# A change to a kernel

A Trainium2 kernel in raw Bass. Each change is traced through the code before it is run; then its result is given, and at the end why.

## The inputs

From the reference program:

~~~python
D_MODEL = 1024
BATCH = 1
SEQ = 1024
DEPTH = 2
CTX_LEN = 256
GRID_W = 64
WIN_HEADS = 8
WIN_KV_HEADS = 2
WIN_GROUP = WIN_HEADS // WIN_KV_HEADS
WIN_HEAD_DIM = 64
WINDOW = 128
BAND_BLOCK = 128
MLA_HEADS = 8
MLA_Q_RANK = 384
MLA_KV_RANK = 256
MLA_NOPE_DIM = 64
MLA_ROPE_DIM = 32
MLA_V_DIM = 64
QUERY_BLOCK = 128
N_EXPERTS = 16
CAPACITY_FACTOR = 2
EXPERT_FF = 1024
ROPE_THETA = 10000.0
LN_EPS = 1e-5
RMS_EPS = 1e-6
NEG_INF = -1e30
ALPHA = (2 * DEPTH) ** 0.25
BETA = (8 * DEPTH) ** -0.25
N_BRANCH = 2
WIN_Q_W = WIN_HEADS * WIN_HEAD_DIM
WIN_KV_W = WIN_KV_HEADS * WIN_HEAD_DIM
MLA_OUT_W = MLA_HEADS * MLA_V_DIM
WIN_SCALE = WIN_HEAD_DIM ** -0.5
MLA_SCALE = (MLA_NOPE_DIM + MLA_ROPE_DIM) ** -0.5
KEY_SIZES = [WIN_KV_W, WIN_KV_W, MLA_KV_RANK, MLA_ROPE_DIM]
QUERY_SIZES = [WIN_Q_W, MLA_Q_RANK, N_BRANCH * D_MODEL]
KEY_COLS = sum(KEY_SIZES)
IN_COLS = KEY_COLS + sum(QUERY_SIZES)
kernel_name = "hybrid_dit_gqa_mla_ecmoe"
_drawn_inputs = setup_inputs
def setup_inputs(seed: int = 0) -> dict:
    key = jax.random.key(seed)
    ks = jax.random.split(key, 24)
    f32 = jnp.float32
    L, D = DEPTH, D_MODEL
    def nrm(k, shape, scale):
        return jax.random.normal(k, shape, f32) * scale
    def gain(k, shape):
        return 1.0 + 0.02 * jax.random.normal(k, shape, f32)
    return {
        "x": nrm(ks[0], (BATCH, SEQ, D), 1.0),
        "c": nrm(ks[1], (BATCH, D), 1.0),
        "ctx": nrm(ks[2], (BATCH, CTX_LEN, D), 1.0),
        "c_ctx": nrm(ks[3], (D,), 1.0),
        "w_ada": nrm(ks[4], (L, D, 6 * D), 0.5 * D ** -0.5),
        "b_ada": nrm(ks[5], (L, 6 * D), 0.02),
        "w_in": nrm(ks[6], (L, D, IN_COLS), D ** -0.5),
        "attn_sink": nrm(ks[7], (L, WIN_HEADS), 0.5),
        "mla_q_norm": gain(ks[8], (L, MLA_Q_RANK)),
        "mla_kv_norm": gain(ks[9], (L, MLA_KV_RANK)),
        "w_uq": nrm(ks[10], (L, MLA_Q_RANK, MLA_HEADS * (MLA_NOPE_DIM + MLA_ROPE_DIM)), MLA_Q_RANK ** -0.5),
        "w_ukv": nrm(ks[11], (L, MLA_KV_RANK, MLA_HEADS * (MLA_NOPE_DIM + MLA_V_DIM)), MLA_KV_RANK ** -0.5),
        "w_oa": nrm(ks[12], (L, WIN_Q_W, D), WIN_Q_W ** -0.5),
        "w_ob": nrm(ks[13], (L, MLA_OUT_W, D), MLA_OUT_W ** -0.5),
        "w_out": nrm(ks[14], (L, D, D), BETA * D ** -0.5),
        "ln1_g": gain(ks[15], (L, D)),
        "ln1_b": nrm(ks[16], (L, D), 0.02),
        "w_router": nrm(ks[17], (L, D, N_EXPERTS), D ** -0.5),
        "w_exp_gate": nrm(ks[18], (L, N_EXPERTS, D, EXPERT_FF), D ** -0.5),
        "w_exp_up": nrm(ks[19], (L, N_EXPERTS, D, EXPERT_FF), D ** -0.5),
        "w_exp_down": nrm(ks[20], (L, N_EXPERTS, EXPERT_FF, D), BETA * EXPERT_FF ** -0.5),
        "ln2_g": gain(ks[21], (L, D)),
        "ln2_b": nrm(ks[22], (L, D), 0.02),
    }
def setup_inputs(seed=0):
    import zlib
    import numpy as np
    out = dict(_drawn_inputs(seed))
    spreads = {}
    factors = {'ctx': 8.0,
     'c_ctx': 4.205,
     'b_ada': 8.0,
     'attn_sink': 64.0,
     'mla_q_norm': 8.0,
     'mla_kv_norm': 8.0,
     'w_uq': 8.0,
     'w_oa': 2.807,
     'w_ob': 2.815}
    for name, (base, spread) in spreads.items():
        noise = np.random.default_rng([zlib.crc32(name.encode()), seed]).standard_normal(out[name].shape)
        drawn = base * np.exp(spread * noise) if base else spread * noise
        out[name] = __import__('jax').numpy.asarray(drawn.astype(out[name].dtype))
    for name, factor in factors.items():
        out[name] = (out[name] * factor).astype(out[name].dtype)
    return out
~~~

## The kernel

This version passes the check below. Parts that the changes do not touch are left out, as marked.

~~~python
from contextlib import ExitStack
import concourse.bass as bass
import numpy as np
from concourse import mybir
F32 = mybir.dt.float32
U32 = mybir.dt.uint32
ALU = mybir.AluOpType
ACT = mybir.ActivationFunctionType
AX = mybir.AxisListType
P = 128
D = 1024
KD = D // P
CTX, SEQ = 256, 1024
TOK = CTX + SEQ
TC, TT = CTX // P, TOK // P
DEPTH = 2
GRID_W = 64
WH, WKV, WD = 8, 2, 64
MH, NOPE, ROPE, MV = 8, 64, 32, 64
QR, KVR = 384, 256
MQ = NOPE + ROPE
# ... lines 22 to 26 left out
WSCALE = float(WD ** -0.5)
MSCALE = float(MQ ** -0.5)
C_KA, C_CKV, C_KR, C_QA, C_CQ, C_G = 0, 256, 512, 544, 1056, 1440
def ds(i, n):
    return slice(i, i + n) if isinstance(i, int) else bass.ds(i, n)
class Sems:
    def __init__(self, sems, before=None):
        self.sems, self.before = sems, before or {}
# ... lines 35 to 63 left out
def build(nc, a, out):
    with ExitStack() as ctx:
# ... lines 66 to 76 left out
        PS = ctx.enter_context(nc.psum_tensor("PS", [P, 8, 512], F32))
# ... lines 78 to 87 left out
        gcol = at(336, DEPTH, 5)
        epsc = at(346, 2)
        sinks = at(352, DEPTH, 2, WH)
        stat = at(384, 96)
        ones1 = at(480, 2)
        R = 512
# ... lines 94 to 111 left out
        w_uq = at(R + 11520, 3, MH * MQ)
# ... lines 113 to 115 left out
        rW = at(R + 17920, 10, WD)
        rC = at(R + 18560, 10, WD)
        latn = at(R + 19200, KVR + QR)
        latTt = at(R + 19840, 5, P)
        ksb = at(R + 20480, MH, MQ)
        qsb = at(R + 21248, MH, MQ)
        qWs = at(R + 22016, 4, P)
        qMs = at(R + 22528, MH, P)
        tmpm = at(R + 23552, 4, ROPE)
        junk = at(R + 23680, QR)
# ... lines 126 to 129 left out
        kaT = at(O + 15360, TOK + P)
# ... lines 131 to 134 left out
        PM = at(R + 10240, 2, 1280)
        PT = at(R + 12800, 40, P)
        PW = at(R + 17920, 1280)
# ... lines 138 to 240 left out
        def x_rows(l, t):
            if l:
                return xs_d[ds(t * P, P), :]
            if isinstance(t, int) and t < TC:
                return a["ctx"][0, t * P:(t + 1) * P, :]
            return a["x"][0, ds((t - TC) * P, P), :]
        def tiles(eng, body, first=0):
            for t in range(first, TC):
                body(t, t, False)
            with eng.Fori(TC, TT - 1) as t:
                body(t, t, False)
# ... lines 252 to 257 stand in the diff
        def led_pairs(l, eng, lead, body):
            lead(0, None if l == 0 else 0)
            if l == 0:
                body(0, 0, None, 0)
            for i in range(3):
                body(i + 1 - l, TC + i * 2, i, i + 1)
            body(4 - l, TC + 6, 3, None)
# ... lines 265 to 321 left out
        def _(sp):
            def ld(dst, src, sem):
                sp.dma_start(dst, src).then_inc(sem, 16)
# ... lines 325 to 331 left out
            def constants():
                for l in range(DEPTH):
                    with nc.allow_non_contiguous_dma(reason="five short columns"):
                        ld(gcol[:, l, 0:2], a["mla_kv_norm"][l].rearrange("(k p) -> p k", p=P), G["const_in"])
                        ld(gcol[:, l, 2:5], a["mla_q_norm"][l].rearrange("(k p) -> p k", p=P), G["const_in"])
                    ld(sinks[:, l, 0, :], a["attn_sink"][l:l + 1, :].to_broadcast([P, WH]), G["const_in"])
            def proj_weights(l):
                w = a["w_in"][l].rearrange("(k p) n -> p k n", p=P)
                parts = [(2, w_p1, w[:, :, C_KA:C_KR], "wp_in"),
# ... lines 341 to 344 left out
                         (8, w_uq, a["w_uq"][l].rearrange("(k p) n -> p k n", p=P), "wu_in")]
                return parts
            def tables(l):
                ld(tabs, a["rope"].rearrange("(t p) n -> p t n", p=P), L[l]["tab_in"])
            def ada_load(l, c, buf, u):
                cols = ds(c * 512, 512)
                ld(buf, a["w_ada"][l].rearrange("(k p) n -> p k n", p=P)[:, :, cols], G[f"ada_in{u}"])
                ld(adb[0:1, u, :], a["b_ada"][l:l + 1, cols], G[f"ada_in{u}"])
            def ada_store(l, c, u):
                sp.wait_ge(G["rowc"], c + (9 if l else -3))
                sp.nop(nofuse=True)
                for v in range(2):
                    ld(mod_d[l, ds(v * 48 + c * 4, 4), :], adr[v:P:32, u, :], G[f"mod_st{u}"])
            for l in range(DEPTH):
                s = L[l]
                for free, dst, src, sem in proj_weights(l):
                    if l:
                        sp.wait_ge(*L[l - 1]("au", 8 * (E - 1) + free))
                    ld(dst, src, s[sem])
# ... lines 364 to 367 left out
                def keep_x(t):
                    sp.wait_ge(*L[0]("g2", t + 1))
                    ld(xs_d[ds(t * P, P), :], xb, L[0]["out_st"])
                if l:
                    keep_x(0)
                def q_tile(t0, u):
                    ld(qMt[0:MQ, u].rearrange("p a b -> p (a b)"), qM_d[ds(t0 + u, 1)].rearrange("o p n -> (o p) n"), s[f"q_in{u}"])
                    ld(qWt[:, u].rearrange("p a b -> p (a b)"), qW_d[ds(t0 + u, 1)].rearrange("o p n -> (o p) n"), s[f"q_in{u}"])
                def step(t, n, last):
# ... lines 377 to 384 stand in the diff
                            ld(mask[:, u, P:], a["wmask"], s["m_in"])
                            ld(mask[:, u, 0:P], a["wmask"][:, 512:640], s["m_in"])
                    sp.wait_ge(*s("h_a", t + 1))
                    sp.wait_ge(*s("h_d", t + 1))
                    ld(hT_d[:, :, ds(t * P, P)], hts, s["h_st"])
                    if not last and l == 0:
                        sp.wait_ge(*s("xT", 2 * t + 2))
# ... lines 392 to 397 stand in the diff
                    ld(qM_d[ds(t, 1)].rearrange("o p n -> (o p) n"), qMs[0:MQ].rearrange("p a b -> p (a b)"), s["qM_st"])
                tiles(sp, step)
# ... lines 400 to 407 stand in the diff
                    if u == 0:
                        ld(mask[:, 0, 384:512], e, s["mk_in0"])
                    else:
                        ld(mask[:, 1, 0:P], e, s["mk_in1"])
                        ld(mask[:, 1, 640:768], e, s["mk_in1"])
                for u in range(2):
# ... lines 414 to 419 left out
                with sp.Fori(1, 4) as lp:
                    for u in range(2):
                        sp.wait_ge(*s("sM", of(l, lp - 1, 16, 48) + 24 * u + 24))
                        sp.nop(nofuse=True)
                        sp.wait_ge(*s("mxW", (lp - l) * 16 + 8 * u + 8))
                        sp.nop(nofuse=True)
                        q_tile(TC + lp * 2, u)
                        edges(lp, u)
                def weights(i, then=None):
                    for u in range(2):
# ... lines 430 to 433 left out
                        ld(mwt[:, u, 0:8, :], wg[:, :, 0, ds(f * P, P)], s[f"mw_in{u}"])
                        ld(mwt[:, u, 8:16, :], wg[:, :, 1, ds(f * P, P)], s[f"mw_in{u}"])
                        for g in range(2):
                            woa = a["w_oa"][l].rearrange("(g c d) n -> g d c n", g=2, d=WD)[g]
                            ld(mwt[g * WD:(g + 1) * WD, u, 16:20, :], woa[:, :, ds(f * P, P)], s[f"mw_in{u}"])
                        ld(mwt[:, u, 20:24, :], a["w_ob"][l].rearrange("(k p) n -> p k n", p=P)[:, :, ds(f * P, P)], s[f"mw_in{u}"])
# ... lines 440 to 463 left out
                def ring_load(e, c):
                    if c < 8:
                        src, blk = a["w_exp_up" if c % 2 else "w_exp_gate"][l], c // 2
                    else:
                        src, blk = a["w_exp_down"][l], c - 8
# ... lines 469 to 587 left out
        def _(pe):
            def mms(o, pairs_, start=True, stop=True):
                n = len(pairs_)
                for i, (lt, rh) in enumerate(pairs_):
                    m = pe.matmul(o, lt, rh, start=start and i == 0, stop=stop and i == n - 1)
                return m
            def tr(o, i):
                return pe.transpose(o, i, ident)
# ... lines 596 to 609 left out
            for l in range(DEPTH):
                s = L[l]
                def x_transposes(t):
                    if l:
                        pe.wait_ge(*L[0]("g2", t + 1))
                    else:
                        pe.wait_ge(*s("x_in", (t + 1) * 16))
                    for c in range(2):
                        for k in range(4):
                            m = tr(PS[:, 4 + c, k * P:(k + 1) * P], xb[:, (c * 4 + k) * P:(c * 4 + k + 1) * P])
                        m.then_inc(s["xT"], 1)
                x_transposes(0)
                if l == 0:
                    pe.wait_ge(G["silc"], 2)
                    def columns(c):
                        pe.wait_ge(G["adR"], c + 1)
                        return tr(PS[:, 7, c * P:(c + 1) * P], adt[:, c, :])
# ... lines 627 to 632 left out
                    pe.wait_ge(G["mod1"], 1)
                pe.wait_ge(*s("wp_in", 16))
                def step(t, n, last):
                    pe.wait_ge(*s("h_a", t + 1))
                    pe.wait_ge(*s("h_d", t + 1))
                    if not (isinstance(t, int) and t == 0):
# ... lines 639 to 645 stand in the diff
                        pe.wait_ge(*L[0]("ylat", 2 * E))
                    mms(PS[:, 2, q0:416], [(hts[:, k, :], w_p2[:, k, q0:416]) for k in range(KD)]).then_inc(s["p2"], 1)
                    if kv_only:
                        pe.nop(nofuse=True).then_inc(s["p0"], 1)
# ... lines 650 to 666 stand in the diff
                    mms(PS[:, 6, :], [(latTt[:, k, :], w_ukv[:, k, 512:1024]) for k in range(2)]).then_inc(s["ukv"], 1)
                    if not last:
# ... lines 669 to 681 stand in the diff
                    for g in (1, 0):
# ... lines 683 to 688 stand in the diff
                            m = tr(PS[0:MQ, 3 + g, h * P:(h + 1) * P], qsb[:, g * 4 + h, :])
                        m.then_inc(s["tQ"], 1)
                tiles(pe, step)
                pe.wait_ge(*s("kT_cp", 2 * TT))
                pe.wait_ge(*s("qM_cp", 2 * TT))
                pe.wait_ge(*s("qW_cp", TT))
                pe.wait_ge(*s("ka_cp", TT))
                def scores(p, lp, n, part):
# ... lines 697 to 699 left out
                    if part == "W":
# ... lines 701 to 705 left out
                        def rows(g):
                            return slice(g * WD, (g + 1) * WD)
# ... lines 708 to 718 left out
                        def context():
                            free()
                            for g in range(2):
                                pe.matmul(PS[:, b + 2 * g, 0:CTX], qWt[rows(g), u, c, :], kaT[rows(g), 0:CTX], start=True, stop=True).then_inc(s["sW"], 1)
# ... lines 723 to 726 left out
                    def some(i):
# ... lines 728 to 737 left out
                        pe.matmul(PS[:, b + i, 0:cn], qMt[0:MQ, u, h, :], kT[0:MQ, h, i * 512:i * 512 + cn], start=True, stop=True).then_inc(s["sM"], 1)
                    return [lambda i=i: some(i) for i in order]
                def transposes(p, lp, n, part, ahead=False):
                    N = p * 8 + n
                    full = lp is not None
                    src = {"A": PM[:, 0], "W": PW, "B": PM[:, 1]}[part]
# ... lines 744 to 763 left out
                    def some(ci, a0, a1):
# ... lines 765 to 771 left out
                        m.then_inc(s["tr"], 1)
# ... lines 773 to 922 left out
                def logits(t):
                    pe.wait_ge(*s("rt_cp", t - TL[l][0] + 1))
                    b = 6 if kind(t) else 7
                    pe.matmul(PS[:, b, ds(t * E, E)], rts, fold, start=True, stop=True).then_inc(s["lg"], 1)
# ... lines 927 to 1097 left out
        def _(act):
# ... lines 1099 to 1102 left out
            for c in range(4):
                act.wait_ge(G["adS"], c + 1)
                A(adt[:, c, :], PS[:, (0, 1, 2, 6)[c], 0:P], ACT.Copy).then_inc(G["adR"], 1)
            for l in range(DEPTH):
                s = L[l]
                def h_half(t, sem_val=None):
                    v = kind(t)
# ... lines 1110 to 1113 left out
                    for k in range(4):
                        m = A(hts[:, k, :], PS[:, 4, k * P:(k + 1) * P], ACT.Identity,
                              scale=modT[:, l, v, 1, k:k + 1], bias=modT[:, l, v, 0, k:k + 1])
                    m.then_inc(s["h_a"], 1)
                def norm_x(t):
                    q = L[0]
                    act.wait_ge(*q("st2", t + 1))
                    A(stat[:, 24:25], stat[:, 27:28], ACT.Sqrt, bias=epsc[:, 0:1]).then_inc(q["sq2"], 1)
                    act.wait_ge(*q("rs2", t + 1))
                    A(o2[:, 0, :], z2[:, 1 if isinstance(t, int) and t == 1 else 0, :], ACT.Identity, scale=stat[:, 12:13], bias=stat[:, 13:14]).then_inc(q["n2"], 1)
                act.wait_ge(G["mod1"], 1 + 2 * l)
                act.wait_ge(G["bars"], 1)
                if l:
                    norm_x(0)
                h_half(0)
                act.wait_ge(G["bars"], 3)
                def step(t, n, last):
# ... lines 1131 to 1148 stand in the diff
                    m.then_inc(s["latc_a"], 1)
                    if not last:
                        h_half(t + 1)
                    for i, g in enumerate((1, 0)):
                        act.wait_ge(*s("ukv", 2 * t + i + 1))
                        if i == 0 and not (isinstance(t, int) and t == 0):
                            act.wait_ge(*s("tK", 2 * t))
                        src = PS[:, 5 + g, :].rearrange("p (h c) -> p h c", h=4)
# ... lines 1157 to 1166 stand in the diff
                tiles(act, step)
                def expo(p, lp, n, part):
                    N, st, b = p * 8 + n, stat_at(n), score_set(part, n)
                    full = lp is not None
                    if part == "W":
                        nk = 640 if full else CTX
                        for g in range(2):
                            act.wait_ge(*s("mxW", 2 * N + 1 + g))
                            A(PW[:, g * nk:(g + 1) * nk], PW[:, g * nk:(g + 1) * nk], ACT.Exp, bias=stat[:, st["negW"] + g:st["negW"] + g + 1],
                              accum_out=stat[:, st["sums"] + g:st["sums"] + g + 1]).then_inc(s["pW"], 1)
                        act.wait_ge(*s("es", N + 1))
                        A(stat[:, st["tot"]:st["tot"] + 2], stat[:, st["es"]:st["es"] + 2], ACT.Exp).then_inc(s["tot"], 1)
# ... lines 1179 to 1182 left out
                    A(PM[:, g, 0:nk], flat(b)[:, 0:nk], ACT.Exp, bias=stat[:, st["negM"] + g:st["negM"] + g + 1],
                      accum_out=stat[:, st["sums"] + 2 + g:st["sums"] + 3 + g]).then_inc(s["pM"], 1)
                def copy_chunks(p, lp, n, part):
                    full = lp is not None
                    for ci, (a0, a1) in enumerate(chunks(part, full)):
                        if full and ci in ON_DVE[part]:
                            continue
                        act.wait_ge(*s("tr", tr_count(l, lp, n, part, ci)))
                        A(PT[:, place(part, n, a0):place(part, n, a1), :].rearrange("p a b -> p (a b)"), turned(part, n, ci, a1 - a0), ACT.Copy).then_inc(s["pt_a"], 1)
                def rows_sum(p, n):
# ... lines 1193 to 1196 left out
                    A(RT.rearrange("p a b -> p (a b)"), PS[:, out_bank(n), 256:512], ACT.Copy).then_inc(s["rt_o"], 1)
# ... lines 1198 to 1219 left out
                def merge_block(i, u):
# ... lines 1221 to 1223 left out
                    if cx:
# ... lines 1225 to 1227 left out
                        A(adr[:, u, :], PS[:, 2, 0:P], ACT.Copy).then_inc(G["rowc"], 1)
# ... lines 1229 to 1235 left out
                    A(sg[:, 1, :], PS[:, 2, :], ACT.Copy).then_inc(s["sg"], 1)
                    A(sg[:, 0, :], PS[:, 2, :], ACT.Copy).then_inc(s["sg"], 1)
# ... lines 1238 to 1245 left out
                def ln_a(t, last=False):
# ... lines 1247 to 1250 left out
                    A(stat[:, 7:8], stat[:, 9:10], ACT.Sqrt, bias=epsc[:, 0:1]).then_inc(s["lnr"], 1)
                    act.wait_ge(*s("lnb", n + 1))
                    A(xn, zt, ACT.Identity, scale=stat[:, 10:11], bias=stat[:, 11:12]).then_inc(s["lnn"], 1)
# ... lines 1254 to 1257 left out
                def scaled(t):
# ... lines 1259 to 1262 left out
                    A(zs, x1t, ACT.Copy, scale=ALPHA).then_inc(s["z_set"], 1)
                def tr_a(t):
# ... lines 1265 to 1269 left out
                    for k in range(4):
                        m = A(h2t[:, k, :], PS[:, 2, k * P:(k + 1) * P], ACT.Identity,
                              scale=lng[:, v, 0, k:k + 1], bias=lng[:, v, 1, k:k + 1])
                    m.then_inc(s["h2a"], 1)
                def logits_a(t):
                    act.wait_ge(*s("rt", t - TL[l][0] + 1))
                    A(rts, PS[:, 4, 0:P], ACT.Copy).then_inc(s["rt_cp"], 1)
# ... lines 1277 to 1282 left out
                def ada_rows(c, u, nth, b):
                    act.wait_ge(G["ada"], 8 + c + 1)
                    act.wait_ge(G[f"mod_st{u}"], 4 * 32 + 32 * nth)
                    A(adr[:, u, :], PS[:, b, 0:P], ACT.Copy).then_inc(G["rowc"], 1)
# ... lines 1287 to 1290 left out
                A(lnc, PS[:, 7, 0:16] if l else PS[:, 7, 64:80], ACT.Copy).then_inc(G["modT_cp"], 1)
# ... lines 1292 to 1319 left out
                A(cand, PS[:, 2, 0:64], ACT.Copy).then_inc(s["sel_up"], 1)
# ... lines 1321 to 1324 left out
                def rows_a(e):
# ... lines 1326 to 1328 left out
                    for k in range(4):
                        m = A(xgT[:, k, 0:P], PS[:, 0, k * P:(k + 1) * P], ACT.Identity,
                              scale=modT[:, l, 0, 4, k:k + 1], bias=modT[:, l, 0, 3, k:k + 1])
                    if l == 0:
                        act.wait_ge(*s("xgT", 2 * e + 2))
                        for k in range(KD):
                            m = A(xgT[:, k, P:N], PS[:, 2, k * 32:(k + 1) * 32], ACT.Identity,
                                  scale=modT[:, l, 1, 4, k:k + 1], bias=modT[:, l, 1, 3, k:k + 1])
# ... lines 1337 to 1345 left out
                def roots_a(b):
                    r = slice(group(b)[0], group(b)[-1] + 1)
                    A(zroot[:, r], zsq[:, r], ACT.Sqrt, scale=1.0 / D, bias=epsc[:, 0:1]).then_inc(s["sq2"], 1)
                def scaled_a(n):
                    act.wait_ge(*s("rs2", 1 if n < EARLY else 3))
                    A(z_tile(n), z_tile(n), ACT.Identity, scale=zrs[:, n:n + 1], bias=znm[:, n:n + 1]).then_inc(s["n2"], 1)
                def row_roots(slot, n):
                    act.wait_ge(*s("rs2", slot + 2))
                    A(froot[:, slot:slot + n], fvar[:, slot:slot + n], ACT.Sqrt, bias=epsc[:, 0:1]).then_inc(s["sq2"], 1)
                def expert(e, last):
# ... lines 1356 to 1367 left out
                    if l == 0 and isinstance(e, int) and e == 0:
                        act.wait_ge(G["modT"], 2)
                        A(modT[:, 1].rearrange("p v a b -> p (v a b)"), PS[:, 7, 0:96], ACT.Copy).then_inc(G["modT_cp"], 1)
# ... lines 1371 to 1379 left out
                    A(UU[:, 0, :], PS[:, 5, 0:256], ACT.Copy).then_inc(s["sil"], 1)
# ... lines 1381 to 1391 left out
        def _(dve):
# ... lines 1393 to 1397 left out
            dve.memset(epsc[:, 1:2], RMS_EPS).then_inc(G["bars"], 1)
# ... lines 1399 to 1414 left out
            def norm_x(t):
# ... lines 1416 to 1424 left out
                dve.bn_aggr(stat[:, 26:28], stat[:, 32:44]).then_inc(q["st2"], 1)
# ... lines 1426 to 1428 left out
                dve.tensor_scalar(stat[:, 13:14], stat[:, 26:27], stat[:, 12:13], -1.0, ALU.mult, ALU.mult).then_inc(q["rs2"], 1)
# ... lines 1430 to 1436 left out
            def rope(dst, src, table, h, half, tmp):
                w = 4 * half
                C = table[:, 0:w]
                S = table[:, w:2 * w]
                x = src.rearrange("p h (a s n) -> p h a s n", a=2, s=2)
                t = tmp.rearrange("p h (a s n) -> p h a s n", a=2, s=2)
                Sv = S.rearrange("p (a s n) -> p a s n", a=2, s=2)
                TTR(dst, src, C.unsqueeze(1).to_broadcast([P, h, w]), ALU.mult)
                for i in range(2):
                    if h == 1:
                        TTR(t[:, 0, :, i, :], x[:, 0, :, 1 - i, :], Sv[:, :, i, :], ALU.mult)
                    else:
                        TTR(t[:, :, :, i, :], x[:, :, :, 1 - i, :], Sv[:, :, i, :].unsqueeze(1).to_broadcast([P, h, 2, half]), ALU.mult)
                dve.drain()
                return TTR(dst, dst, tmp, ALU.add)
            for l in range(DEPTH):
                s = L[l]
                def zeros():
                    dve.memset(kaT[:, TOK:], 0.0)
                    dve.memset(va[:, TT, :], 0.0)
                    dve.drain()
                def h_half(t):
                    v = kind(t)
# ... lines 1460 to 1463 left out
                    for k in range(4):
                        m = dve.tensor_scalar(hts[:, 4 + k, :], PS[:, 5, k * P:(k + 1) * P], modT[:, l, v, 1, 4 + k:5 + k],
                                              modT[:, l, v, 0, 4 + k:5 + k], ALU.mult, ALU.add)
                    m.then_inc(s["h_d"], 1)
                h_half(0)
                if l == 0:
                    dve.wait_ge(G["const_in"], 16 * 6)
                    for i in range(DEPTH):
                        dve.tensor_scalar(sinks[:, i, 1, :], sinks[:, i, 0, :], -1.0, None, ALU.mult).then_inc(G["bars"], 1)
                def step(t, n, last):
                    tab = tabs[:, ds(t, 1), :].rearrange("p o n -> p (o n)")
                    if l and not last:
                        norm_x(t + 1)
# ... lines 1477 to 1487 stand in the diff
                    if not (isinstance(t, int) and t == 0):
                        dve.wait_ge(*s("tW", t))
                    dve.tensor_copy(va[:, ds(t, 1), :].rearrange("p o n -> p (o n)"), PS[:, 1, P:2 * P])
# ... lines 1491 to 1502 stand in the diff
                        dve.wait_ge(*s("uq", 2 * t + g + 1))
                        src = PS[:, 3 + g, 0:384].rearrange("p (h c) -> p h c", h=4)
                        dve.tensor_copy(qsb[:, g * 4:(g + 1) * 4, 0:NOPE], src[:, :, 0:NOPE])
                        m = rope(qsb[:, g * 4:(g + 1) * 4, NOPE:], src[:, :, NOPE:], tab[:, 128:192], 4, 8, tmpm)
                        dve.drain() if g == 0 else None
# ... lines 1508 to 1515 stand in the diff
                tiles(dve, step)
                dve.wait_ge(*s("m_in", 64))
                def maxima(p, lp, n, part, between):
                    st, b, g = stat_at(n), score_set(part, n), "AB".index(part)
                    neg = stat[:, st["negM"] + g:st["negM"] + g + 1]
                    if lp is None:
# ... lines 1522 to 1532 left out
                def copy_chunk(p, lp, n, part, ci=0):
# ... lines 1534 to 1536 left out
                    dve.wait_ge(*s("tr", tr_count(l, lp, n, part, ci)))
                    dve.tensor_copy(PT[:, place(part, n, a0):place(part, n, a1), :].rearrange("p a b -> p (a b)"), turned(part, n, ci, a1 - a0)).then_inc(s["pt_d"], 1)
                def masked(p, lp, n, prev=None):
# ... lines 1540 to 1546 left out
                    if prev:
                        dve.wait_ge(*s("tr", tr_count(l, *prev, "W", len(chunks("W", prev[0] is not None)) - 1)))
                    for g in range(2):
                        c0 = (0, (896 if full else 1024))[g]
                        m0 = (P, (0 if full else P))[g]
                        dve.nop(nofuse=True)
                        dve.tensor_tensor_reduce(out=PW[:, g * nk:(g + 1) * nk], in0=flat(b)[:, c0:c0 + nk], in1=mask[:, u, m0:m0 + nk],
                                                 scale=WSCALE, scalar=-3.0e38, op0=ALU.add, op1=ALU.max, accum_out=stat[:, 30 + g:31 + g])
                        dve.drain()
                        h = 4 * g + c
                        dve.tensor_scalar(stat[:, st["negW"] + g:st["negW"] + g + 1], stat[:, 30 + g:31 + g], -1.0, sinks[:, l, 1, h:h + 1],
                                          ALU.mult, ALU.min).then_inc(s["mxW"], 1)
                    dve.drain()
                    both = sinks[:, l, 0, :].rearrange("p (g c) -> p g c", g=2)[:, :, c]
                    TTR(stat[:, st["es"]:st["es"] + 2], stat[:, st["negW"]:st["negW"] + 2], both, ALU.add).then_inc(s["es"], 1)
# ... lines 1562 to 1569 left out
                def repeated(n):
                    st = stat_at(n)
                    dve.drain()
                    dve.tensor_copy(rcb.rearrange("p j (g d) -> p (j g) d", g=2), stat[:, st["rc"]:st["rc"] + 4].unsqueeze(2).to_broadcast([P, 4, 64])).then_inc(s["rc"], 1)
                def results(p, t0, n):
                    dve.wait_ge(*s("rt_o", p * 8 + n + 1))
                    TTR(oT[:, :, n % 4, ds((t0 + n // 4) * P, P)], PS[:, out_bank(n), 0:256].rearrange("p (a b) -> p a b", a=2), RT, ALU.mult).then_inc(s["ob"], 1)
# ... lines 1577 to 1612 left out
                def merge_block(f, u, n):
                    cx = 1 - l
                    (a0, an), (b0, bn) = CH[l][-2:]
                    W = mwt[:, u]
# ... lines 1617 to 1683 left out
                def ln_d(t, last=False):
# ... lines 1685 to 1687 left out
                    TTR(zt, PS[:, 0:2, :].rearrange("p b n -> p (b n)"), m2b[:, v, :], ALU.mult).then_inc(s["y_used"], 1)
                    dve.drain()
                    dve.wait_ge(*s("xr_in", (n + 1) * 16))
                    dve.scalar_tensor_tensor(out=zt, in0=xr, scalar=ALPHA, in1=zt, op0=ALU.mult, op1=ALU.add).then_inc(s["zs"], 1)
# ... lines 1692 to 1695 left out
                    dve.bn_aggr(stat[:, 8:10], stat[:, 12:24]).then_inc(s["lnv"], 1)
# ... lines 1697 to 1699 left out
                    dve.tensor_scalar(stat[:, 11:12], stat[:, 8:9], stat[:, 10:11], -1.0, ALU.mult, ALU.mult).then_inc(s["lnb"], 1)
# ... lines 1701 to 1724 left out
                def softmax_a(ts, n0, count, dst, bank):
# ... lines 1726 to 1730 left out
                    TTR(dst, lg, stat[:, n0:n0 + m].unsqueeze(2).to_broadcast([P, m, E]), ALU.subtract).then_inc(s["sm_m"], 1)
# ... lines 1732 to 1745 left out
                def context_step(t):
                    if t == TC + 1:
                        softmax_a(range(TC), 40, TC, affc, 6)
                    if t == TC + 2:
                        softmax_b(affc, TC, 40, 1)
                        TTR(affc, affc, stat[:, 40:40 + TC].unsqueeze(2).to_broadcast([P, TC, E]), ALU.mult).then_inc(s["aff"], 1)
# ... lines 1752 to 1783 left out
                TTR(affp[:, TC:, :].rearrange("p (t h) e -> p h t e", h=2), afft[:, TC:, :].rearrange("p (h t) e -> p h t e", h=2),
                    stat[:, 32:40].rearrange("p (h t) -> p h t", h=2).unsqueeze(3).to_broadcast([P, 2, 4, E]), ALU.mult).then_inc(s["aff"], 1)
# ... lines 1786 to 1879 left out
                def roots_d(b):
# ... lines 1881 to 1884 left out
                    TTR(znm[:, r], zneg[:, r], zrs[:, r], ALU.mult).then_inc(s["rs2"], 1)
                def gain(n):
                    dve.wait_ge(*s("n2", n + 1))
                    TTR(z_tile(n), z_tile(n), gb2[:, 0, :], ALU.mult).then_inc(s["gm"], 1)
# ... lines 1889 to 1908 left out
                def row_scaled(i, r):
                    slot = 2 * i + r
                    dve.scalar_tensor_tensor(out=zrow[i][:, r, :], in0=zrow[i][:, r, :], scalar=frs[:, slot:slot + 1], in1=gbh[:, 1, :],
                                             op0=ALU.mult, op1=ALU.add).then_inc(G["fz"], 1)
                def rows_out(e, last):
# ... lines 1914 to 1929 left out
                    if l == 0:
                        dve.wait_ge(*s("yt", 8 * e + 1))
                        dve.scalar_tensor_tensor(out=Yc, in0=PS[:, 7, 0:256], scalar=affC[:, ds(e, 1)], in1=m5c,
                                                 op0=ALU.mult, op1=ALU.mult).then_inc(s["yctx"], 1)
# ... lines 1934 to 1978 left out
                def expert(e, last):
# ... lines 1980 to 1982 left out
                    for f in range(KD):
                        dve.wait_ge(*s("sil", e * 9 + f + 1))
                        TTR(actT[:, f, 0:N], silb[:, f % 2, 0:N], PS[:, 3 + f % 2, N:2 * N], ALU.mult).then_inc(s["act"], 1)
# ... lines 1986 to 2012 left out
        def _(pool):
# ... lines 2014 to 2018 left out
            for l in range(DEPTH):
                s = L[l]
                tl = TL[l][0]
                pool.wait_ge(*s("kT_cp", 2 * TT))
                pool.wait_ge(*s("qM_cp", 2 * TT))
                pool.wait_ge(*s("qW_cp", TT))
                pool.wait_ge(*s("ka_cp", TT))
# ... lines 2026 to 2028 left out
                def near_keys(lp, u):
                    b = lp * 2 + u + 1
                    pool.tensor_copy(kwm[:, u, CTX:512], kaT[:, ds(b * P, 2 * P)]).then_inc(s["kw"], 1)
                    pool.tensor_copy(kwf[:, u, :], kaT[:, ds((b + 2) * P, P)]).then_inc(s["kw"], 1)
                    pool.tensor_copy(vw[:, u], va[:, ds(b, 3), :]).then_inc(s["kw"], 1)
# ... lines 2034 to 2039 left out
                def take(t):
# ... lines 2041 to 2048 left out
                    for c in range(2):
                        if not (isinstance(n, int) and n == 1):
                            pool.wait_ge(*s("y" if c else "y_mid", n))
                        pool.tensor_copy(mst[:, c * 4:c * 4 + 4, :], mrgT[:, c * 4:c * 4 + 4, ds(t * P, P)]).then_inc(s["mst"], 1)
# ... lines 2053 to 2090 left out
                def bias(n):
# ... lines 2092 to 2137 left out
                if l == 0:
                    pool.wait_ge(*s("sc", 32 * E))
                    with pool.Fori(TC, TT) as t:
                        pool.wait_ge(*s("n2", t))
                        pool.dma_start(z2[:, 0, :], z_d[ds(t * P, P), :]).then_inc(s["z_in0"], 16)
_INS = ["x", "c", "ctx", "c_ctx", "w_ada", "b_ada", "w_in", "attn_sink", "mla_q_norm", "mla_kv_norm", "w_uq", "w_ukv",
        "w_oa", "w_ob", "w_out", "ln1_g", "ln1_b", "w_router", "w_exp_gate", "w_exp_up", "w_exp_down", "ln2_g", "ln2_b"]
def _tables():
# ... lines 2146 to 2157 left out
    rope = np.concatenate([still, lat], 0).astype(np.float32)
# ... lines 2159 to 2183 left out
~~~

## The check

Each version is built for the chip and then run in the instruction-level simulator with its race detector on. The run must end, and the outputs must be finite and agree with the reference within bounds. A version can fail by a data race, a semaphore race, a deadlock, NaN or inf, wrong values, a read of memory that it has not written, or a refusal by the build. The simulator fills memory that was never written with NaN and refuses most reads of bytes that still belong to an earlier tile.

## Change 1, to the kernel above

~~~diff
--- before.py
+++ after.py
@@ -252,6 +252,10 @@
             body(TT - 1, TT - 1, True)
         def kind(t):
             return 1 if isinstance(t, int) and t < TC else 0
+        def keys_only(l, t):
+            return l == DEPTH - 1 and kind(t) == 1
+        def stored(l, t):
+            return 16 * (t - TC if l == DEPTH - 1 else t)
         def mod_bc(l, v, part):
             r = (v * 6 + part) * KD
             return mod_d[l, r:r + KD, :].rearrange("(o k) p -> o (k p)", o=1).to_broadcast([P, D])
@@ -377,8 +381,8 @@
                     if last:
                         if l:
                             sp.wait_ge(*L[0]("g2", TT))
-                        sp.wait_ge(*s("qM_st", 16 * (TT - 1)))
-                        sp.wait_ge(*s("qW_st", 16 * (TT - 1)))
+                        sp.wait_ge(*s("qM_st", stored(l, TT - 1)))
+                        sp.wait_ge(*s("qW_st", stored(l, TT - 1)))
                         for u in range(2):
                             q_tile(TL[l][0], u)
                         for u in range(2):
@@ -392,6 +396,8 @@
                         ld(xb, x_rows(l, t + 1), s["x_in"])
                     if not last and l:
                         keep_x(t + 1)
+                    if keys_only(l, t):
+                        return
                     sp.wait_ge(*s("qW_cp", t + 1))
                     ld(qW_d[ds(t, 1)].rearrange("o p n -> (o p) n"), qWs.rearrange("p a b -> p (a b)"), s["qW_st"])
                     sp.wait_ge(*s("qM_cp", 2 * t + 2))
@@ -400,8 +406,8 @@
                 sp.wait_ge(*s("h_st", 16 * TT))
                 if l:
                     sp.wait_ge(*L[0]("out_st", 16 * TT))
-                sp.wait_ge(*s("qM_st", 16 * TT))
-                sp.wait_ge(*s("qW_st", 16 * TT))
+                sp.wait_ge(*s("qM_st", stored(l, TT)))
+                sp.wait_ge(*s("qW_st", stored(l, TT)))
                 sp.wait_ge(*s("m_in", 64))
                 def edges(lp, u):
                     e = a["edge"][u, ds(lp, 1)].rearrange("o p n -> (o p) n")
@@ -639,7 +645,7 @@
                         pe.wait_ge(*s("norm", t))
                         pe.wait_ge(*s("ka_cp", t))
                     mms(PS[:, 1, :], [(hts[:, k, :], w_p1[:, k, :]) for k in range(KD)]).then_inc(s["p1"], 1)
-                    kv_only = l == DEPTH - 1 and isinstance(t, int) and t < TC
+                    kv_only = keys_only(l, t)
                     q0 = 384 if kv_only else 0
                     pe.wait_ge(*s("wk_in", 16 * 2))
                     if l and isinstance(t, int) and t == 0:
@@ -650,17 +656,22 @@
                     else:
                         pe.wait_ge(*s("wq_in", 16))
                         mms(PS[:, 0, :], [(hts[:, k, :], w_q[:, k, :].rearrange("p (g j d) -> p j g d", g=2, j=4)) for k in range(KD)]).then_inc(s["p0"], 1)
+                    if kv_only:
+                        if t:
+                            pe.wait_ge(*s("kT_cp", 2 * t))
+                        x_transposes(t + 1)
                     pe.wait_ge(*s("norm", t + 1))
                     if not (isinstance(t, int) and t == 0):
                         pe.wait_ge(*s("qW_cp", t))
                         pe.wait_ge(*s("qM_cp", 2 * t))
                         pe.wait_ge(*s("kT_cp", 2 * t))
                     for k in range(2):
-                        tr(PS[:, 7, k * P:(k + 1) * P], latn[:, k * P:(k + 1) * P])
-                    for k in range(1 if kv_only else 3):
-                        m = tr(PS[:, 3, k * P:(k + 1) * P], latn[:, KVR + k * P:KVR + (k + 1) * P])
+                        m = tr(PS[:, 7, k * P:(k + 1) * P], latn[:, k * P:(k + 1) * P])
+                    if not kv_only:
+                        for k in range(3):
+                            m = tr(PS[:, 3, k * P:(k + 1) * P], latn[:, KVR + k * P:KVR + (k + 1) * P])
                     m.then_inc(s["latT"], 1)
-                    if not last:
+                    if not last and not kv_only:
                         x_transposes(t + 1)
                     pe.wait_ge(*s("latc_a", t + 1))
                     pe.wait_ge(*s("wu_in", 16 * 2))
@@ -669,13 +680,16 @@
                         pe.wait_ge(*s("h_d", t + 2))
                         pe.wait_ge(*s("h_a", t + 2))
                     mms(PS[:, 5, :], [(latTt[:, k, :], w_ukv[:, k, 0:512]) for k in range(2)]).then_inc(s["ukv"], 1)
-                    pe.wait_ge(*s("latc_d", t + 1))
-                    for h in range(2):
-                        n = MQ if kv_only else 384
-                        mms(PS[:, 3 + h, 0:n], [(latTt[:, 2 + k, :], w_uq[:, k, h * 384:h * 384 + n]) for k in range(1 if kv_only else 3)]).then_inc(s["uq"], 1)
+                    if kv_only:
+                        pe.nop(nofuse=True).then_inc(s["uq"], 2)
+                    else:
+                        pe.wait_ge(*s("latc_d", t + 1))
+                        for h in range(2):
+                            mms(PS[:, 3 + h, 0:384], [(latTt[:, 2 + k, :], w_uq[:, k, h * 384:h * 384 + 384]) for k in range(3)]).then_inc(s["uq"], 1)
                     pe.wait_ge(*s("ropeW", t + 1))
-                    for k in range(4):
-                        tr(PS[:, 7, k * P:(k + 1) * P], rW[:, 2 * k:2 * k + 2, :])
+                    if not kv_only:
+                        for k in range(4):
+                            tr(PS[:, 7, k * P:(k + 1) * P], rW[:, 2 * k:2 * k + 2, :])
                     tr(PS[:, 1, 0:P], rW[:, 8:10, :]).then_inc(s["tW"], 1)
                     pe.wait_ge(*s("kr", t + 1))
                     pe.wait_ge(*s("kn", t + 1))
@@ -683,6 +697,9 @@
                         for h in range(4):
                             m = tr(PS[0:MQ, 5 + g, h * P:(h + 1) * P], ksb[:, g * 4 + h, :])
                         m.then_inc(s["tK"], 1)
+                    if kv_only:
+                        pe.nop(nofuse=True).then_inc(s["tQ"], 2)
+                        return
                     pe.wait_ge(*s("qro", t + 1))
                     for g in range(2):
                         for h in range(4):
@@ -1131,18 +1148,24 @@
                     if l and not last:
                         norm_x(t + 1)
                     act.wait_ge(*s("p1", t + 1))
+                    kv_only = keys_only(l, t)
                     A(junk[:, 0:KVR], PS[:, 1, 256:512], ACT.Square, accum_out=stat[:, 0:1])
                     act.drain()
-                    act.wait_ge(*s("p2", t + 1))
-                    A(junk[:, 0:QR], PS[:, 2, 0:QR], ACT.Square, accum_out=stat[:, 1:2])
-                    act.drain()
-                    A(stat[:, 2:3], stat[:, 0:1], ACT.Sqrt, scale=1.0 / KVR, bias=epsc[:, 1:2])
-                    A(stat[:, 3:4], stat[:, 1:2], ACT.Sqrt, scale=1.0 / QR, bias=epsc[:, 1:2]).then_inc(s["rms"], 1)
+                    if not kv_only:
+                        act.wait_ge(*s("p2", t + 1))
+                        A(junk[:, 0:QR], PS[:, 2, 0:QR], ACT.Square, accum_out=stat[:, 1:2])
+                        act.drain()
+                    m = A(stat[:, 2:3], stat[:, 0:1], ACT.Sqrt, scale=1.0 / KVR, bias=epsc[:, 1:2])
+                    if not kv_only:
+                        m = A(stat[:, 3:4], stat[:, 1:2], ACT.Sqrt, scale=1.0 / QR, bias=epsc[:, 1:2])
+                    m.then_inc(s["rms"], 1)
                     act.wait_ge(*s("rstd", t + 1))
                     if not (isinstance(t, int) and t == 0):
                         act.wait_ge(*s("latT", t))
-                    A(latn[:, 0:KVR], PS[:, 1, 256:512], ACT.Copy, scale=stat[:, 4:5])
-                    A(latn[:, KVR:], PS[:, 2, 0:QR], ACT.Copy, scale=stat[:, 5:6]).then_inc(s["norm"], 1)
+                    m = A(latn[:, 0:KVR], PS[:, 1, 256:512], ACT.Copy, scale=stat[:, 4:5])
+                    if not kv_only:
+                        m = A(latn[:, KVR:], PS[:, 2, 0:QR], ACT.Copy, scale=stat[:, 5:6])
+                    m.then_inc(s["norm"], 1)
                     act.wait_ge(*s("latT", t + 1))
                     for k in range(2):
                         m = A(latTt[:, k, :], PS[:, 7, k * P:(k + 1) * P], ACT.Copy, scale=gcol[:, l, k:k + 1])
@@ -1157,10 +1180,13 @@
                         A(V[:, ds(t, 1), g * 256:(g + 1) * 256].rearrange("p o (h c) -> p (o h) c", h=4), src[:, :, NOPE:], ACT.Copy)
                         m = A(ksb[:, g * 4:(g + 1) * 4, 0:NOPE], src[:, :, 0:NOPE], ACT.Copy)
                     m.then_inc(s["kn"], 1)
-                    act.wait_ge(*s("tW", t + 1))
-                    if not (isinstance(t, int) and t == 0):
-                        act.wait_ge(*s("qW_st", 16 * t))
-                    A(qWs.rearrange("p a b -> p (a b)"), PS[:, 7, :], ACT.Copy).then_inc(s["qW_cp"], 1)
+                    if kv_only:
+                        act.nop(nofuse=True).then_inc(s["qW_cp"], 1)
+                    else:
+                        act.wait_ge(*s("tW", t + 1))
+                        if not (isinstance(t, int) and t == TC * l):
+                            act.wait_ge(*s("qW_st", stored(l, t)))
+                        A(qWs.rearrange("p a b -> p (a b)"), PS[:, 7, :], ACT.Copy).then_inc(s["qW_cp"], 1)
                     for i, g in enumerate((1, 0)):
                         act.wait_ge(*s("tK", 2 * t + i + 1))
                         A(kT[0:MQ, g * 4:(g + 1) * 4, ds(t * P, P)], PS[0:MQ, 5 + g, :].rearrange("p (h c) -> p h c", h=4), ACT.Copy).then_inc(s["kT_cp"], 1)
@@ -1477,11 +1503,16 @@
                     if last:
                         zeros()
                     dve.wait_ge(*s("rms", t + 1))
-                    dve.reciprocal(stat[:, 4:6], stat[:, 2:4]).then_inc(s["rstd"], 1)
-                    dve.wait_ge(*s("latT", t + 1))
-                    for k in range(3):
-                        m = dve.tensor_scalar(latTt[:, 2 + k, :], PS[:, 3, k * P:(k + 1) * P], gcol[:, l, 2 + k:3 + k], None, ALU.mult)
-                    m.then_inc(s["latc_d"], 1)
+                    kv_only = keys_only(l, t)
+                    kv = slice(4, 5 if kv_only else 6)
+                    dve.reciprocal(stat[:, kv], stat[:, 2:3 if kv_only else 4]).then_inc(s["rstd"], 1)
+                    if kv_only:
+                        dve.nop(nofuse=True).then_inc(s["latc_d"], 1)
+                    else:
+                        dve.wait_ge(*s("latT", t + 1))
+                        for k in range(3):
+                            m = dve.tensor_scalar(latTt[:, 2 + k, :], PS[:, 3, k * P:(k + 1) * P], gcol[:, l, 2 + k:3 + k], None, ALU.mult)
+                        m.then_inc(s["latc_d"], 1)
                     if not last:
                         h_half(t + 1)
                     dve.wait_ge(*s("p0", t + 1))
@@ -1491,12 +1522,19 @@
                     if isinstance(t, int) and t == 0:
                         dve.wait_ge(*s("tab_in", 16))
                     src = PS[:, 0:2, :].rearrange("p b n -> p (b n)")[:, 0:640].rearrange("p (h c) -> p h c", c=WD)
-                    rope(rW, src, tab[:, 0:128], 10, 16, rC).then_inc(s["ropeW"], 1)
+                    heads = slice(8 if kv_only else 0, 10)
+                    rope(rW[:, heads], src[:, heads], tab[:, 0:128], 2 if kv_only else 10, 16, rC[:, heads]).then_inc(s["ropeW"], 1)
                     rope(krr.unsqueeze(1), PS[:, 2, QR:QR + ROPE].unsqueeze(1), tab[:, 128:192], 1, 8, krt.unsqueeze(1))
                     dve.drain()
                     if not (isinstance(t, int) and t == 0):
                         dve.wait_ge(*s("tK", 2 * t))
                     dve.tensor_copy(ksb[:, :, NOPE:], krr.unsqueeze(1).to_broadcast([P, MH, ROPE])).then_inc(s["kr"], 1)
+                    if kv_only:
+                        dve.nop(nofuse=True).then_inc(s["qro"], 1)
+                        dve.wait_ge(*s("tW", t + 1))
+                        dve.tensor_copy(kaT[:, ds(t * P, P)], PS[:, 1, 0:P]).then_inc(s["ka_cp"], 1)
+                        dve.nop(nofuse=True).then_inc(s["qM_cp"], 2)
+                        return
                     if not (isinstance(t, int) and t == 0):
                         dve.wait_ge(*s("tQ", 2 * t))
                     for g in range(2):
@@ -1508,8 +1546,8 @@
                     m.then_inc(s["qro"], 1)
                     dve.wait_ge(*s("tW", t + 1))
                     dve.tensor_copy(kaT[:, ds(t * P, P)], PS[:, 1, 0:P]).then_inc(s["ka_cp"], 1)
-                    if not (isinstance(t, int) and t == 0):
-                        dve.wait_ge(*s("qM_st", 16 * t))
+                    if not (isinstance(t, int) and t == TC * l):
+                        dve.wait_ge(*s("qM_st", stored(l, t)))
                     for g in range(2):
                         dve.wait_ge(*s("tQ", 2 * t + g + 1))
                         dve.tensor_scalar(qMs[0:MQ, g * 4:(g + 1) * 4, :].rearrange("p a b -> p (a b)"), PS[0:MQ, 3 + g, :], MSCALE, None, ALU.mult).then_inc(s["qM_cp"], 1)
~~~

### Trace

1. Hunks in order.
- Helpers `keys_only` (layer 1, t = 0, 1) and `stored` (16(t−2) in layer 1).
- SP: `qM_st`/`qW_st` waits use `stored`; kv tiles return before the `qW_d`/`qM_d` stores.
- PE: `x_transposes(t+1)` (banks 4, 5) moves before the `norm` wait; dropped for kv: bank 3 transposes, `uq` matmuls (banks 3, 4), bank 7 `rW` transposes, `tQ` transposes; nops raise `uq` and `tQ` by 2.
- ACT: bank 2 Square, second Sqrt, `latn[:, KVR:]` and the `qWs` copy dropped; a nop raises `qW_cp`.
- DVE: reciprocal on one column; nops for `latc_d`, `qro`, `qM_cp`; rope on heads 8:10; early return.

2. Store counts. Layer 1 stores for t = 2..9, eight tiles. `stored(1, 9)` = 112 is seven stores (t = 2..8), all issued before the wait; `stored(1, 10)` = 128 is eight. Layer 0 keeps 16t. `q_tile(TL[l][0], u)` loads `qM_d[t0+u]`; `TL` is left out, but `n = t - TL[l][0]` and the body numbering `i + 1 - l` in `led_pairs` treat layer 1 as starting at TC, so rows 2, 3 are read, and those are stored by 112.

3. The skip `isinstance(t, int) and t == TC * l`. `tiles` runs t = 2..8 under `eng.Fori(TC, TT - 1)`, so t = 2 is a register and the skip never fires in layer 1. The wait then runs with `stored(1, 2)` = 0, which is met at once; t = 3 needs 16, the store of tile 2; t = 9 needs 112. Each store waits on `qW_cp` t+1 or `qM_cp` 2t+2, raised after the copy, so stores are issued one at a time and the thresholds are unambiguous. At t = 2, earlier readers of `qWs`/`qMs` are layer 0 stores, closed by the layer 0 wait `qM_st`/`qW_st` 160 far earlier. What `s(...)` does with a zero count stands in lines left out.

4. Counts per kv tile: `latT` 1, `uq` 2, `tW` 1, `tK` 2, `tQ` 2, `rms`, `norm`, `rstd`, `latc_d`, `qro`, `qW_cp`, `ka_cp` 1 each, `qM_cp` 2, `xT` 2. All equal the old totals, so `2 * TT` and `TT` waits at the end are met. Increments by 2 on `uq`, `tQ` and `qM_cp` are new; thresholds waiting on them are even (`qM_cp` 2t, `tQ` 2t).

5. Moved `x_transposes(t+1)`, cycle? It waits `L[0]("g2", t+2)`. ACT's step begins with `norm_x(t + 1)` before `p1`, and so does DVE's, before `rms`. Neither needs anything PE issues later in step t, so no deadlock forms.

6. Moved `x_transposes`, hazards on banks 4 and 5. For t = 0, readers are `h_half(0)` on ACT (bank 4) and DVE (bank 5), closed by `h_a` 1 and `h_d` 1 at the step head. For t = 1, bank 5 was last read by ACT's `kT` copy of step 0; `pe.wait_ge(*s("kT_cp", 2 * t))` = 2 closes it. Bank 4 has no `uq` or `tQ` writer in step 0 any more. The later `ukv` write into bank 5 waits `h_d`, `h_a` t+2. ACT's `h_half(t+1)` follows its `latT` wait; DVE's now runs without a `latT` wait, so it overwrites `hts[:, 4+k]` after the `xT` wait (lines left out). `xT` is attached to transposes issued after the `p1`/`p2` matmuls, and the Trainium skill ("PSUM — Partial Sum Buffer") states matmuls complete in program order, so those reads of `hts` are done.

7. Bank 1. ACT reads `PS[:, 1, 256:512]` in the Square and the `latn` copy (raises `norm` t+1). DVE reads `PS[:, 1, P:2 * P]` into `va` and heads 8:10 (columns 512:640 of the flat view, bank 1, 0:128) in rope. Before, DVE waited `latT` t+1, which PE raises only after `norm` t+1. That wait goes with the removed block. What remains before the `va` copy: `rms`, `h_half(t+1)`, `p0` (a nop), `tW` t. Does `h_half(t+1)` imply `norm`? It needs `xT` 2t+4, and `x_transposes` now stands before `pe.wait_ge(*s("norm", t + 1))`. So it does not, by the printed lines. At t = 0: DVE raises `rstd` 1; ACT starts the `latn` copy of 256 columns from bank 1; DVE runs four `tensor_scalar` then reads bank 1. Nothing printed orders them. The Trainium skill ("PSUM — Partial Sum Buffer") states that ScalarE-read with VectorE-read on one bank and quadrant collides, disjoint columns included. One opening: lines 1460–1463 of DVE's `h_half` are left out. ACT's `h_half` and DVE's write `hts`, so they hold `xT` and `h_st` waits; SP's `h_st` t+1 waits only `h_a`/`h_d` t+1, which precede `norm`. No printed chain reaches `norm`.

8. Bank 2. DVE ropes `PS[:, 2, QR:QR + ROPE]`, written by `p2`. ACT no longer waits `p2`, so `rms` no longer carries it. `p0` is a PE nop, which the same skill page says is no completion signal. But `xT` 2t+4 follows `p2` in matmul order, and `h_half(t+1)` precedes the rope, so this closes provided the unseen `xT` wait is there, which reading bank 5 requires.

9. Nop signals. `qW_cp` nop replaces the bank 7 copy. PE step t+1 writes bank 7 after `kT_cp` 2t+2, which follows ACT's `latTt` reads in a FIFO queue. `qM_cp` guarded banks 3, 4, unread in kv tiles. `tQ` nop guards `qsb`, untouched in kv tiles. `latc_d` guarded bank 3. At t = 2, bank 3 and 7 writes follow `norm` 3 and `kT_cp` 4. ACT's removed `tW` wait: the `tW` transpose writes bank 1 after `ropeW`; ACT's `latn` read is done by the `norm` wait on PE. Closed.

10. `stat[:, 2:3]`: Sqrt at t+1 against DVE's reciprocal at t: ACT waited `rstd` t+1. `stat[:, 3]`, `stat[:, 5]` rewritten at t = 2 before use. `rW[:, 8:10]`: the write at t+1 follows `tW` t+1. Shapes [P, 2, 64] with h = 2 take the general branch of `rope`; legal. No read of unwritten bytes appears: `latTt[:, 2:5]`, `qsb`, `qWs` are rewritten before use at t = 2.

11. Weighing. Counts balance and no cycle appears. The one open fault is step 7: with the `latT` wait gone and `x_transposes` ahead of the `norm` wait, DVE's bank 1 reads (`va` copy, rope) are unordered against ACT's `latn` copy from bank 1 at layer 1, t = 0. It is a read against a read, so it counts only as a bank conflict; in time, DVE's four `tensor_scalar` ops likely outlast ACT's one copy, but no semaphore orders them. The forecast is a PSUM bank conflict, with a real chance of passing if an unseen wait in `h_half` closes it or read-read overlap is not flagged.

Verdict before the run: it fails with a data race (chance of passing: 40 in 100).

### Result

The version failed with a data race.

~~~text
PsumBankConflict: PSUM bank conflict (core 0): DVE READ(PS) and the earlier Activation READ(PS) both use PSUM bank 1, partitions 0-31, and nothing orders them: the earlier instruction is Activation instruction #1131 and engine DVE is only synchronized with Activation instructions through #1130.
Prior Instruction I-14399 : ACT Activation wait:S[rstd]>=11 out=[dt.float32@arena_set+19712:[[53200, 128], [1, 256]]] in=[dt.float32@PS_set+768:[[4096, 128], [1, 256]], 0, dt.float32@arena_set+388:[[53200, 128], [1, 1]], 0] func=ActivationFunctionType.Copy  update:S[norm]++1
Current Instruction I-18962 : DVE TensorCopy wait:S[p0]>=11 out=[dt.float32@arena_set+43264:[[53200, 128], [1, 128]]] in=[dt.float32@PS_set+640:[[4096, 128], [1, 128]]] 
~~~

## Trying a fix

Step 7 found this fault: the message's DVE copy from `PS_set+640` is the `va` copy, and ACT's copy from `PS_set+768` updating `norm` is `latn`. DVE is synchronized only through Activation #1130, not #1131. A `norm` t+1 wait after `h_half` keeps the earlier start.

~~~diff
--- before.py
+++ after.py
@@ -1516,4 +1516,6 @@
                     if not last:
                         h_half(t + 1)
+                    if kv_only:
+                        dve.wait_ge(*s("norm", t + 1))
                     dve.wait_ge(*s("p0", t + 1))
                     if not (isinstance(t, int) and t == 0):
~~~

In a kv tile `norm` t+1 is raised by ACT's last read of bank 1, so both the `va` copy and the rope reads follow it. ACT needs only `rstd` t+1 and `latT` t there, both available before DVE's new wait, so no cycle forms, and no count changes. The remaining risk is a second fault hidden behind this one, in the bank 2 rope read, the nop signals or a left-out wait. Chance of passing: 83 in 100.

The patched version passed the check.

The run confirms that a `norm` t + 1 wait ahead of the `va` copy orders both bank 1 reads, and that no further fault shows in the simulator; the patched version was not run on a chip. The patch cures the fault. Only the overlap of these reads with ScalarE's `latn` copy is given up; the early `h_half(t + 1)` stays. A `latT` t + 1 wait there would carry `norm` too.

## Why change 1 failed

The rule, from the message and from the Trainium skill ("PSUM — Partial Sum Buffer"): two engines may not touch one bank × quadrant unordered, reads at disjoint columns included. Before the change, VectorE's `latT` wait carried `norm`. On a chip an overlap raises `PSUM_COLLISION` and readers can get wrong data; whether these two overlap in time was not run.

The trace in hindsight. Step 7 decided it. One remark in step 4 is too wide: it calls the thresholds on the semaphores raised by 2 even, but `uq` and `tQ` are also waited on at `2 * t + g + 1`, odd for g = 0. Those waits run only in tiles that raise them by 1, so its conclusion stands. Step 9 is too wide in calling banks 3 and 4 unread in kv tiles: ScalarE's `h_half(t + 1)` reads bank 4 there. The reads that `qM_cp` guarded are gone, and PE's `h_a` waits cover ScalarE's read, so that conclusion stands too. The result settles step 11's two doubts: no left-out wait in VectorE's `h_half` reaches `norm`, and a read against a read is flagged. Steps 2 (`TL`; its quoted `n = t - TL[l][0]` stands in no printed line, only `t - TL[l][0] + 1` does), 3 (a zero count in `s(...)`), 5 (VectorE's `norm_x`), 6 and 8 (the `xT` wait in `h_half`) rested on left-out lines; the patched version keeps those places unchanged and passes in the simulator. Step 11's guess that four `tensor_scalar` ops outlast the ScalarE copy was not run.

To carry over. When a branch drops a block or moves a signal earlier, list what each lost wait implied through other engines, then recheck every PSUM bank × quadrant that two of TensorE, ScalarE and VectorE touch for a remaining chain between them, two reads and disjoint columns included.
